# A change to a kernel

A Trainium2 kernel in Tile for eight cores. Each change is traced through the code before it is run; then its result is given, and at the end why.

## The inputs

From the reference program:

~~~python
D_MODEL = 1024
BATCH = 1
SEQ = 512
DEPTH = 2
N_MIXERS = 2
N_RET = (DEPTH + 1) // 2
N_LRU = DEPTH // 2
RET_HEADS = D_MODEL // 256
RET_DK = 256
RET_DV = 2 * RET_DK
RET_QK_W = RET_HEADS * RET_DK
RET_V_W = RET_HEADS * RET_DV
RET_CHUNK = 128
ROPE_BASE = 10000.0
LRU_WIDTH = 1536
LRU_BLOCK = 256
LRU_BLOCKS = LRU_WIDTH // LRU_BLOCK
LRU_CONV = 4
LRU_C = 8.0
D_FF = ((8 * D_MODEL // 3 + 255) // 256) * 256
NORM_EPS = 1e-6
kernel_name = "hybrid_retention_rglru_sandwich"
_drawn_inputs = setup_float32
def setup_float32(seed: int = 0) -> dict:
    key = jax.random.key(0)
    ks = jax.random.split(key, 16)
    f32 = jnp.float32
    def normal(k, shape, fan_in):
        return jax.random.normal(k, shape, f32) * (fan_in ** -0.5)
    x = jax.random.normal(ks[0], (BATCH, SEQ, D_MODEL), f32)
    ret_w_in = normal(ks[1], (N_RET, D_MODEL, 2 * RET_QK_W + 2 * RET_V_W), D_MODEL)
    ret_w_out = normal(ks[2], (N_RET, RET_V_W, D_MODEL), RET_V_W)
    lru_w_in = normal(ks[3], (N_LRU, D_MODEL, 2 * LRU_WIDTH), D_MODEL)
    lru_conv_w = normal(ks[4], (N_LRU, LRU_CONV, LRU_WIDTH), LRU_CONV)
    lru_conv_b = 0.01 * jax.random.normal(ks[5], (N_LRU, LRU_WIDTH), f32)
    lru_gate_w = normal(ks[6], (N_LRU, 2, LRU_BLOCKS, LRU_BLOCK, LRU_BLOCK), LRU_BLOCK)
    lru_gate_b = 0.01 * jax.random.normal(ks[7], (N_LRU, 2, LRU_BLOCKS, LRU_BLOCK), f32)
    a0 = jax.random.uniform(ks[8], (N_LRU, LRU_WIDTH), f32, minval=0.9, maxval=0.999)
    lru_a_param = jnp.log(a0) - jnp.log1p(-a0)
    lru_w_out = normal(ks[9], (N_LRU, LRU_WIDTH, D_MODEL), LRU_WIDTH)
    norm_g = 1.0 + 0.02 * jax.random.normal(ks[10], (DEPTH, 4, D_MODEL), f32)
    ffn_w_in = normal(ks[11], (DEPTH, D_MODEL, 2 * D_FF), D_MODEL)
    ffn_w_out = normal(ks[12], (DEPTH, D_FF, D_MODEL), D_FF)
    return {"x": x, "ret_w_in": ret_w_in, "ret_w_out": ret_w_out,
            "lru_w_in": lru_w_in, "lru_conv_w": lru_conv_w, "lru_conv_b": lru_conv_b,
            "lru_gate_w": lru_gate_w, "lru_gate_b": lru_gate_b, "lru_a_param": lru_a_param,
            "lru_w_out": lru_w_out, "norm_g": norm_g,
            "ffn_w_in": ffn_w_in, "ffn_w_out": ffn_w_out}
def setup_float32(seed=0):
    import zlib
    import numpy as np
    out = dict(_drawn_inputs(seed))
    spreads = {}
    factors = {'lru_gate_b': 22.854}
    for name, (base, spread) in spreads.items():
        noise = np.random.default_rng([zlib.crc32(name.encode()), seed]).standard_normal(out[name].shape)
        drawn = base * np.exp(spread * noise) if base else spread * noise
        out[name] = __import__('jax').numpy.asarray(drawn.astype(out[name].dtype))
    for name, factor in factors.items():
        out[name] = (out[name] * factor).astype(out[name].dtype)
    return out
def setup_inputs():
    return {k: jnp.asarray(v).astype(jnp.bfloat16) for k, v in setup_float32(0).items()}
~~~

## The kernel

This version passes the check below. Parts that the changes do not touch are left out, as marked.

~~~python
import math
import numpy as np
import ml_dtypes
import concourse.bass as bass
from concourse import mybir
from concourse.libnrt import PhysicalAddress, get_dma_mask_from_physical, logical_to_physical_core_id
BF = mybir.dt.bfloat16
F32 = mybir.dt.float32
ACT = mybir.ActivationFunctionType
ALU = mybir.AluOpType
EPS = 1e-6
D = 1024
T4 = ("core_b", "hbm")
def input_shard_spec():
    return {
        "ret_w_out": (None, T4, None),
        "ffn_w_out": (None, T4, None),
    }
def phys_of(arm, r):
    base = arm.logical - arm.logical % 8
    return logical_to_physical_core_id(base + r, node_id_4=arm.pa.node_id, trn_type="TRN2")
def p2p(tc, cc, plan):
    for arm in tc.SwitchCoreId([mybir.EngineType.Pool]):
        me = arm.logical % 8
        src = arm.pa.phys
        items = plan(me)
        legal = []
        for (r, dst, s, ne, sem) in items:
            pd = phys_of(arm, r)
            legal.append((pd, get_dma_mask_from_physical(src, pd) if pd != src else 0xFFFF))
        taken, masks = 0, [0] * len(items)
        for i in sorted(range(len(items)), key=lambda i: bin(legal[i][1]).count("1")):
            free = [e for e in range(16) if (legal[i][1] & ~taken) >> e & 1][: items[i][3]]
            assert len(free) == items[i][3]
            masks[i] = sum(1 << e for e in free)
            taken |= masks[i]
        ts = []
        for i, (r, dst, s, ne, sem) in enumerate(items):
            pa = PhysicalAddress.from_phys(legal[i][0])
            ts.append(bass.RemoteDMATransfer(
                dma_engine_mask=masks[i], src=s,
                dst=bass.Dst(dst, rid=pa.rid, pnc=pa.pnc, write_sem=sem.sem)))
        if ts:
            cc.remote_dma_fused(ts)
def host_tables():
    bf = ml_dtypes.bfloat16
    L = np.zeros((128, 4, 128), np.float32)
# ... lines 48 to 97 left out
MAGIC = float(0x5F3759DF)
I32 = mybir.dt.int32
MANUAL = (mybir.EngineType.PE, mybir.EngineType.Activation, mybir.EngineType.DVE,
          mybir.EngineType.Pool, mybir.EngineType.SP)
def kernel(tc, ins, outs):
# ... lines 103 to 109 left out
    f_a = pid_a % 4
    p_a = pid_a // 4
    ds = bass.ds
    V, S, G = nc.vector, nc.scalar, nc.gpsimd
    last = {}
    def mm(*a, **k):
        i = nc.tensor.matmul(*a, **k)
        last["pe"] = i
        return i
    def dma(gate=False, **k):
        i = nc.sync.dma_start(**k)
        if gate and "pe" in last:
            tc.add_manual_dep(i.ins, last["pe"].ins.name,
                              mybir.DependencyInfo(mybir.DependencyClass.Sync, mybir.DependencyReason.DATA), reason="pace")
        return i
    def bc(ap, n, pos):
        sh = list(ap.shape)
        sh.insert(pos, n)
        return ap.unsqueeze(pos).to_broadcast(sh)
    with tc.sbuf_pool(name="wp", bufs=1) as wp, tc.sbuf_pool(name="sp", bufs=1) as sp, \
            tc.sbuf_pool(name="tmp", bufs=2) as tp, \
            tc.psum_pool(name="pa", bufs=4) as pa_, tc.psum_pool(name="po", bufs=2) as po_, \
            tc.psum_pool(name="pm", bufs=2) as pm_, tc.manual_schedule(engines=set(MANUAL)):
        def big(shape=(128, 512), dt=F32):
            return pa_.tile(list(shape), dt, name="pbig", tag="pbig")
        def misc(shape, dt=F32):
            return pm_.tile(shape, dt, name="pmisc", tag="pmisc")
        fin = [sp.tile([128, 8, 256], BF, name=f"fin{c}") for c in range(2)]
        xs = [fin[0][:, 4 * c:4 * c + 4, :].rearrange("p a b -> p (a b)") for c in range(2)]
        x2 = ins["x"][0]
        tabA = sp.tile([128, 189], BF, name="tabA")
        grows = sp.tile([64, 128], BF, name="grows")
        xr = sp.tile([64, D], BF, name="xr")
        prow = sp.tile([96, 128], BF, name="prow")
        tabC = sp.tile([128, 642], F32, name="tabC")
        tabB = sp.tile([128, 1280], BF, name="tabB")
        dma(out=xs[0], in_=x2[ds(p * 128, 128), :])
        sdma = S.dma_start
        sdma(out=tabA[:], in_=tab["A"][ds(pid_a, 1), :, :])
        sdma(out=xs[1], in_=x2[ds((3 - p_a) * 128, 128), :])
        sdma(out=grows[:], in_=ins["norm_g"].rearrange("l j (k c) -> (l j k) c", c=128))
        rw = ins["ret_w_in"][0].rearrange("(k p) c -> p k c", p=128)
        wret = wp.tile([128, 8 * 1536], BF, name="wret", tag="W1")
        rofs = [0]
        def load_w(ncols, off):
            t = wret[:, 8 * rofs[0]:8 * (rofs[0] + ncols)].rearrange("p (k c) -> p k c", k=8)
            rofs[0] += ncols
            for i in range(0, 8, 4):
                dma(out=t[:, i:i + 4, :], in_=rw[:, i:i + 4, ds(off, ncols)])
            return t
        wk = load_w(256, 1024 + f * 256)
        dma(out=tabC[:], in_=tab["C"][ds(pid, 1), :, :])
        wv = load_w(512, 2048 + f * 512)
        wq = load_w(256, f * 256)
        dma(out=tabB[:], in_=tab["B"][ds(pid, 1), :, :])
        wg = load_w(512, 4096 + f * 512)
        for c in range(2):
            sdma(out=xr[32 * c:32 * c + 32, :], in_=x2[ds((p_a if c == 0 else 3 - p_a) * 128 + f_a * 32, 32), :])
        sdma(out=prow[0:48, :], in_=ins["lru_conv_w"][0].rearrange("j (k c) -> (j k) c", c=128))
        sdma(out=prow[48:60, :], in_=ins["lru_conv_b"].rearrange("j (k c) -> (j k) c", c=128))
        sdma(out=prow[60:84, :], in_=ins["lru_gate_b"][0].rearrange("g n (k c) -> (g n k) c", c=128))
        sdma(out=prow[84:96, :], in_=ins["lru_a_param"].rearrange("j (k c) -> (j k) c", c=128))
        wro = wp.tile([128, 4, D], BF, name="wro", tag="wro")
        ro = ins["ret_w_out"][0].rearrange("(k p) c -> p k c", p=128)
        for k in range(0, 4, 2):
            dma(out=wro[:, k:k + 2, :], in_=ro[:, k:k + 2, :])
        wf = [None, None]
        def ffn_in_pieces(l):
            wi = wp.tile([128, 8, 1408], BF, name=f"wfi{l}")
            wt = wp.tile([128, 8, 128], BF, name=f"wft{l}", tag="wft")
            wf[l] = [wi, None, wt]
            src = ins["ffn_w_in"][l].rearrange("(k p) c -> p k c", p=128)
            for k in range(0, 8, 2):
                for o, so in ((0, f * 704), (704, f * 704 + 2816)):
                    yield dma(gate=True, out=wi[:, k:k + 2, o:o + 704], in_=src[:, k:k + 2, ds(so, 704)])
            G.tensor_copy(wt[:, :, 0:64], wi[:, :, 640:704])
            G.tensor_copy(wt[:, :, 64:128], wi[:, :, 1344:1408])
        def ffn_out_pieces(l):
            woA = wp.tile([128, 4, D], BF, name=f"wfoA{l}", tag="wro")
            woB = wp.tile([128, 2, D], BF, name=f"wfoB{l}", tag="wfoB")
            wf[l][1] = lambda k: woA[:, k, :] if k < 4 else woB[:, k - 4, :]
            so = ins["ffn_w_out"][l]
            for k in range(0, 4, 2):
                yield dma(gate=True, out=woA[:, k:k + 2, :], in_=so[128 * k:128 * k + 256, :].rearrange("(k p) c -> p k c", p=128))
            yield dma(gate=True, out=woB[:, 0, :], in_=so[512:640, :])
            yield dma(gate=True, out=woB[0:64, 1, :], in_=so[640:704, :])
# ... lines 196 to 200 left out
        def lru_pieces():
            wlru = wp.tile([128, 12 * 1024], BF, name="wlru", tag="W1")
            wu = wlru[:, 0:4096].rearrange("p (k c) -> p k c", k=8)
            wy = wlru[:, 4096:7168].rearrange("p (k c) -> p k c", k=8)
            wlo = wlru[:, 7168:10240].rearrange("p (k c) -> p k c", k=3)
            wgF = wlru[:, 10240:11264].rearrange("p (g k c) -> p g k c", g=2, k=2)
            wgH = wlru[:, 11264:11776].rearrange("p (g k c) -> p g k c", g=2, k=2)
            lru.update(wu=wu, wy=wy, wlo=wlo, wgF=wgF, wgH=wgH)
            lw = ins["lru_w_in"][0].rearrange("(k p) c -> p k c", p=128)
            gw = ins["lru_gate_w"][0]
            lo = ins["lru_w_out"][0]
            for k in range(0, 8, 4):
                dma(gate=True, out=wu[:, k:k + 4, 0:256], in_=lw[:, k:k + 4, ds(cF + 1536, 256)])
                yield
                dma(gate=True, out=wu[:, k:k + 4, 256:384], in_=lw[:, k:k + 4, ds(cHo + 1536, 128)])
                dma(gate=True, out=wu[:, k:k + 4, 384:512], in_=lw[:, k:k + 4, ds(cHx + 1536, 128)])
                yield
            for k in range(0, 8, 4):
                dma(gate=True, out=wy[:, k:k + 4, 0:256], in_=lw[:, k:k + 4, ds(cF, 256)])
                dma(gate=True, out=wy[:, k:k + 4, 256:384], in_=lw[:, k:k + 4, ds(cHo, 128)])
                yield
            for g in range(2):
                dma(gate=True, out=wgF[:, g, :, :], in_=gw[g, ds(Fb, 1), :, :].rearrange("o (k p) c -> p (o k) c", p=128))
                dma(gate=True, out=wgH[:, g, 0, :], in_=gw[g, ds(Hb, 1), ds(fo * 128, 128), ds(fo * 128, 128)].rearrange("o p c -> p (o c)"))
                dma(gate=True, out=wgH[:, g, 1, :], in_=gw[g, ds(Hb, 1), ds(128 - fo * 128, 128), ds(fo * 128, 128)].rearrange("o p c -> p (o c)"))
                yield
            dma(gate=True, out=wlo[:, 0:2, :], in_=lo[ds(cF, 256), :].rearrange("(k p) c -> p k c", p=128))
            yield
            dma(gate=True, out=wlo[:, 2, :], in_=lo[ds(cHo, 128), :])
            yield
        gpost = sp.tile([128, 256], BF, name="gpost")
        def gpost_pieces():
            for q in range(4):
                dma(gate=True, out=gpost[32 * q:32 * q + 32, :],
                    in_=ins["norm_g"][1, 3:4, 256 * q:256 * q + 256].broadcast_to([32, 256]))
            yield
        def chain(*gens):
            for g in gens:
                yield from g
        def pump(gen, n=1):
            for _ in range(n):
                next(gen, None)
        kT_o = sp.tile([128, 2, 256], BF, name="kT_o")
        v_o = sp.tile([128, 2, 512], BF, name="v_o")
        rsb = [[sp.tile([128, D], BF, name=f"rs{b}{c}") for c in range(2)] for b in range(2)]
        hTa = [[sp.tile([128, 4, 8, 32], BF, name=f"hTa{b}{c}") for c in range(2)] for b in range(2)]
        halo = [sp.tile([128, 8, 3], BF, name=f"halo{c}") for c in range(2)]
        cin = [sp.tile([128, 3], F32, name=f"cin{c}") for c in range(2)]
        dummy = [sp.tile([128, 6], BF, name=f"dummy{c}") for c in range(2)]
        onesD = sp.tile([128, 128], BF, name="onesD")
        onesF = sp.tile([128, 128], F32, name="onesF")
        G.memset(onesD[:], 1.0 / D)
        G.memset(onesF[:], 1.0)
        c16 = sp.tile([128, 1], F32, name="c16")
        G.memset(c16[:], 1.0 / 16.0)
        shared = dummy + [kT_o, v_o] + [t for r in rsb for t in r] + [t for r in hTa for t in r] + halo + cin + fin
        ident = tabA[:, 0:128]
        S4 = tabA[:, 128:160]
# ... lines 259 to 261 left out
        Bq = tabC[:, 514:642]
        Lm = tabB[:, 768:1280].rearrange("p (q c) -> p q c", q=4)
        def rsqrt(src, n, name):
            v = tp.tile([128, n], F32, name=f"nv{n}", bufs=3)
            y = tp.tile([128, n], F32, name=f"ny{n}", bufs=3)
            t = tp.tile([128, n], F32, name=f"nt{n}", bufs=2)
            V.tensor_scalar(v[:], src, EPS, None, ALU.add)
            V.tensor_scalar(y[:].bitcast(I32), v[:].bitcast(I32), -0.5, MAGIC, ALU.mult, ALU.add)
            for _ in range(2):
                V.tensor_tensor(t[:], y[:], y[:], ALU.mult)
                V.scalar_tensor_tensor(t[:], t[:], -0.5, v[:], ALU.mult, ALU.mult)
                V.scalar_tensor_tensor(y[:], t[:], 1.5, y[:], ALU.add, ALU.mult)
            return y
        with tc.collective(replica_groups=[list(range(8))], shared_outs=[t[:] for t in shared], sems=22) as cc:
            sems = list(cc.sems)
            new_sem = lambda: sems.pop(0)
            hT0 = fin[1]
            gT = sp.tile([128, 64], F32, name="gT")
            rst = [None, None]
            ss = [tp.tile([128, 1], F32, name="ss") for c in range(2)]
            def xtr(c):
                pt = big((128, 8, 128), BF)
                for k in range(8):
                    nc.tensor.transpose(pt[:, k, :], xs[c][:, 128 * k:128 * k + 128], ident)
                if c == 0:
                    pg = misc([128, 64], BF)
                    nc.tensor.transpose(pg[:], grows[:], tabA[0:64, 0:64])
                    V.tensor_copy(gT[:], pg[:])
                V.tensor_tensor(hT0[:, 0:5, 128 * c:128 * c + 128], pt[:, 0:5, :], bc(gT[:, 0:5], 128, 2), ALU.mult)
                for k in range(5, 8):
                    S.activation(hT0[:, k, 128 * c:128 * c + 128], pt[:, k, :], ACT.Identity, scale=gT[:, k:k + 1])
            def xstat(c):
                junk = tp.tile([128, D], BF, name="junk", tag="part")
                S.activation(junk[:], xs[c], ACT.Square, scale=1.0 / 32.0, accum_out=ss[c][:])
            def xrstd(c):
                rst[c] = rsqrt(ss[c][:], 1, "x")
            xstat(0)
            xtr(0)
            xtr(1)
            xstat(1)
            def proj_fm(w):
                ps = big((128, 2, 256))
                for m in range(2):
                    for k in range(8):
                        mm(ps[:, m, :], w[:, k, 128 * m:128 * m + 128], hT0[:, k, :], start=(k == 0), stop=(k == 7))
                return ps
            def rope(ps, name):
                t1 = tp.tile([128, 2, 256], F32, name="rt1", tag="th")
                t2 = tp.tile([128, 2, 256], F32, name="rt2", tag="th")
                V.tensor_tensor(t1[:], ps[:], bc(cosr[:], 2, 1), ALU.mult)
                V.tensor_tensor(t2[:], ps[:], bc(sinr[:], 2, 1), ALU.mult)
                o = sp.tile([128, 2, 256], BF, name=name, tag="xn1" + ("0" if name == "kT" else "1"))
                V.tensor_tensor(o[:, 0, :], t1[:, 0, :], t2[:, 1, :], ALU.subtract)
                V.tensor_tensor(o[:, 1, :], t2[:, 0, :], t1[:, 1, :], ALU.add)
                return o
# ... lines 317 to 320 left out
            for c in range(2):
                dg = tp.tile([128, 128], F32, name="dg", tag="hs")
                V.tensor_scalar(dg[:], ident, rst[c][:], None, ALU.mult)
                mm(pr[:, 128 * c:128 * c + 128], onesF[:], dg[:], start=True, stop=True)
            cosr = sp.tile([128, 256], F32, name="cosr", tag="xn00")
            sinr = sp.tile([128, 256], F32, name="sinr", tag="xn01")
# ... lines 327 to 331 left out
            def proj_tm(w, c):
                ps = big()
                for k in range(8):
                    mm(ps[:], hT0[:, k, 128 * c:128 * c + 128], w[:, k, :], start=(k == 0), stop=(k == 7))
                return ps
            v = sp.tile([128, 2, 512], BF, name="v", tag="h1")
            for c in range(2):
                ps = proj_tm(wv, c)
                S.activation(v[:, c, :], ps[:], ACT.Identity, scale=rst[c][:])
            s2 = new_sem()
            p2p(tc, cc, lambda me: [((me + 4) % 8, v_o[:], v[:], 8, s2)])
            pq = proj_fm(wq)
            qT = rope(pq, "qT")
            px = big((128, 8, 64), BF)
            for k in range(8):
                nc.tensor.transpose(px[:, k, :], xr[:, 128 * k:128 * k + 128], tabA[0:64, 0:64])
            xT = sp.tile([128, 8, 64], BF, name="xT")
            S.copy(xT[:], px[:])
            xres = [xT[:, :, 0:32], xT[:, :, 32:64]]
            pv = misc([128, 29])
            mm(pv[:], prow[:], sel, start=True, stop=True)
            prm = sp.tile([128, 29], F32, name="prm")
            S.copy(prm[:], pv[:])
            tapcol = lambda j, i: prm[:, 2 * j + i:2 * j + i + 1] if i < 2 else prm[:, 8 + 4 * (i - 2) + j:9 + 4 * (i - 2) + j]
            ab = sp.tile([128, 3], F32, name="ab")
            S.activation(ab[:], prm[:, 26:29], ACT.Abs)
            S.activation(ab[:], ab[:], ACT.Exp, scale=-1.0)
            S.activation(ab[:], ab[:], ACT.Ln, bias=1.0)
            sg = sp.tile([128, 2, 512], BF, name="sg")
            def gproj(c):
                ps = proj_tm(wg, c)
                S.activation(sg[:, c, :], ps[:], ACT.Silu, scale=rst[c][:])
            gproj(0)
            cc.wait_inc(s, 8, acquire=[kT_o[:]], expected_ns=2500)
            P1 = sp.tile([128, 2, 256], BF, name="P1")
            P2 = sp.tile([128, 2, 128], BF, name="P2")
            srcs = [(kT, 0), (kT_o, 0), (kT, 1), (kT_o, 1)]
            for i in (0, 1, 2, 3):
                kt, c = srcs[i]
                n = 256 if i < 2 else 128
                ps = big((128, n))
                for m in range(2):
                    mm(ps[:], kt[:, m, 128 * c:128 * c + 128], qT[:, m, 256 - n:256], start=(m == 0), stop=(m == 1))
                dst = P1[:, i, :] if i < 2 else P2[:, i - 2, :]
                off = 256 * i if i < 2 else 512 + 128 * (i - 2)
                V.tensor_tensor(dst, ps[:], tabB[:, off:off + n], ALU.mult)
            cc.wait_inc(s2, 8, acquire=[v_o[:]], expected_ns=2500)
            def av(c):
                po = big()
                terms = [(P1[:, 0, 128 * c:128 * c + 128], v[:, 0, :])]
                if c == 1:
                    terms.append((P2[:, 0, :], v[:, 1, :]))
                terms.append((P1[:, 1, 128 * c:128 * c + 128], v_o[:, 0, :]))
                if c == 1:
                    terms.append((P2[:, 1, :], v_o[:, 1, :]))
                for i, (l, r) in enumerate(terms):
                    mm(po[:], l, r, start=(i == 0), stop=(i == len(terms) - 1))
                st = tp.tile([128, 6], F32, name="bst")
                V.bn_stats(st[:], po[:])
                mv = tp.tile([128, 2], F32, name="bmv")
                V.bn_aggr(mv[:], st[:])
                rr = rsqrt(mv[:, 1:2], 1, "ln")
                on = tp.tile([128, 512], BF, name="on", tag="pn")
                V.tensor_scalar(on[:], po[:], mv[:, 0:1], rr[:], ALU.subtract, ALU.mult)
                og = tp.tile([128, 512], BF, name="og", tag="ub")
                V.tensor_tensor(og[:], on[:], sg[:, c, :], ALU.mult)
                return og
            def out_proj(lhs, w, nk, dst, klast=128):
                pt = tp.tile([128, D], BF, name="part")
                for h in range(2):
                    ps = po_.tile([128, 512], F32, name="pout", tag="pout")
# ... lines 403 to 417 left out
            def finish_attn(c, og):
                pt = misc([128, 4, 128], BF)
                for i in range(4):
                    nc.tensor.transpose(pt[:, i, :], og[:, 128 * i:128 * i + 128], ident)
                ogT = tp.tile([128, 4, 128], BF, name="ogT", tag="xg")
                S.copy(ogT[:, 0:2, :], pt[:, 0:2, :])
                V.tensor_copy(ogT[:, 2:4, :], pt[:, 2:4, :])
                yield from out_proj(lambda k: ogT[:, k, :], lambda k: wro[:, k, :], 4, rsb[0][c])
            def post(b, c, g1, g2, dst, with_halo=False):
                rs = rsb[b % 2][c]
                cc.wait_inc(rs_sem.pop(0), 16, acquire=[rs[:]], expected_ns=2200)
                ps = misc([128, 320])
                pmv = ps[:, 0:256].rearrange("p (k t) -> p k t", k=8)
                for k in range(8):
                    mm(pmv[:, k, :], rs[:, 128 * k:128 * k + 128], S4, start=True, stop=True)
                sq = tp.tile([128, 8, 32], BF, name="sq")
                S.activation(sq[:], pmv, ACT.Square)
                mg = tp.tile([128, 8, 32], F32, name="mg")
                V.tensor_tensor(mg[:], pmv, bc(gT[:, g1:g1 + 8], 32, 2), ALU.mult)
                yield
                for k in range(8):
                    mm(ps[:, 256:288], onesD[:], sq[:, k, :], start=(k == 0), stop=(k == 7))
                r = rsqrt(ps[:, 256:288], 32, "p")
                V.tensor_tensor(mg[:], mg[:], bc(r[:], 8, 1), ALU.mult)
                xn = sp.tile([128, 8, 32], F32, name=f"xn{b}{c}", tag=f"xn{b}{c}")
                V.tensor_tensor(xn[:], mg[:], xres[c], ALU.add)
                xres[c] = xn[:]
                sq2 = tp.tile([128, 8, 32], BF, name="sq2")
                S.activation(sq2[:], xn[:], ACT.Square)
                xg = tp.tile([128, 8, 32], F32, name="xg")
                V.tensor_tensor(xg[:], xn[:], bc(gT[:, g2:g2 + 8], 32, 2), ALU.mult)
                yield
                for k in range(8):
                    mm(ps[:, 288:320], onesD[:], sq2[:, k, :], start=(k == 0), stop=(k == 7))
                r2 = rsqrt(ps[:, 288:320], 32, "p")
                hs = tp.tile([128, 8, 32], BF, name="hs")
                V.tensor_tensor(hs[:], xg[:], bc(r2[:], 8, 1), ALU.mult)
                s = new_sem()
                if with_halo:
                    hh = tp.tile([128, 8, 3], BF, name="hh")
                    V.tensor_copy(hh[:], hs[:, :, 29:32])
                    sh = new_sem()
                    def plan(me):
                        o = [((me // 4) * 4 + j, dst[:, me % 4], hs[:], 2, s) for j in range(4)]
                        if me % 4 == 3:
                            o += [((1 - me // 4) * 4 + j, halo[c][:], hh[:], 2, sh) for j in range(4)]
                        return o
                    p2p(tc, cc, plan)
                    ag_wait[c] = [(s, 8, dst), (sh, 2, halo[c])]
                else:
                    p2p(tc, cc, lambda me: [((me // 4) * 4 + j, dst[:, me % 4], hs[:], 4, s) for j in range(4)])
                    ag_wait[c] = [(s, 16, dst)]
                yield
            ag_wait = [None, None]
            def gathered(c):
                for (s, n, t) in ag_wait[c]:
                    cc.wait_inc(s, n, acquire=[t[:]], expected_ns=2200)
            def ffn(l, c, hT, dst):
                wi, wo, wt = wf[l]
                gathered(c)
                hv = lambda k: hT[:, :, k, :]
                act = tp.tile([128, 6, 128], BF, name="act")
                for tiles in ((0, 1, 2), (3, 4)):
                    n = len(tiles)
                    pgt = big((128, n, 128))
                    put = big((128, n, 128))
                    for i, m in enumerate(tiles):
                        for (d_, off) in ((pgt, 0), (put, 704)):
                            for k in range(8):
                                mm(d_[:, i, :], wi[:, k, off + 128 * m:off + 128 * m + 128], hv(k), start=(k == 0), stop=(k == 7))
                        if i == n - 1:
                            sgt = tp.tile([128, n, 128], BF, name=f"sgt{n}")
                            S.activation(sgt[:], pgt[:], ACT.Silu)
                            V.tensor_tensor(act[:, tiles[0]:tiles[0] + n, :], put[:], sgt[:], ALU.mult)
                        yield
                ptl = big((128, 128))
                for k in range(8):
                    mm(ptl[:], wt[:, k, :], hv(k), start=(k == 0), stop=(k == 7))
                stl = tp.tile([128, 128], BF, name="stl")
                S.activation(stl[0:64, :], ptl[0:64, :], ACT.Silu)
                V.tensor_tensor(act[0:64, 5, :], ptl[64:128, :], stl[0:64, :], ALU.mult)
                yield
                yield from out_proj(lambda k: act[:, k, :], wf[l][1], 6, dst, klast=64)
            dgc = sp.tile([128, 16, 128], BF, name="dgc")
            def conv_diags():
                for i in range(4):
                    for j in range(4):
                        G.tensor_scalar(dgc[:, 4 * i + j, :], ident, tapcol(j, i), None, ALU.mult)
            hb = sp.tile([128, 6], F32, name="hb")
            nsp = sp.tile([128, 3], F32, name="nsp")
            def lru_params():
                V.tensor_scalar(hb[:], prm[:, 20:26], 0.5, None, ALU.mult)
                V.tensor_scalar(nsp[:], prm[:, 26:29], -1.0, 0.0, ALU.mult, ALU.max)
                V.tensor_tensor(nsp[:], nsp[:], ab[:], ALU.add)
                V.tensor_scalar(nsp[:], nsp[:], -4.0, None, ALU.mult)
            upre = [sp.tile([128, 4, 131], BF, name=f"upre{c}") for c in range(2)]
            hfin = [None, None]
            def lru_block(c, hT, dst):
                wu, wy, wgF, wgH = lru["wu"], lru["wy"], lru["wgF"], lru["wgH"]
                gathered(c)
                hv = lambda k: hT[:, :, k, :]
                pu = big((128, 4, 128))
                ph = misc([128, 4, 3])
                for i in range(4):
# ... lines 522 to 531 left out
                else:
                    ht = tp.tile([128, 4, 3], F32, name="ht")
                    V.tensor_scalar(ht[:], upre[0][:, :, 128:131], m01[:, 1:2], None, ALU.mult)
                    V.scalar_tensor_tensor(up[:, :, 0:3], ph[:], m01[:, 0:1], ht[:], ALU.mult, ALU.add)
                yield
                pc = big((128, 4, 128))
                for i in range(4):
                    for j in range(4):
                        mm(pc[:, i, :], dgc[:, 4 * i + j, :], up[:, i, j:j + 128], start=(j == 0), stop=(j == 3))
                ub = tp.tile([128, 4, 128], BF, name="ub")
                for i in range(4):
                    if i % 2 == 0:
                        S.activation(ub[:, i, :], pc[:, i, :], ACT.Identity, bias=prm[:, 16 + i:17 + i])
                    else:
                        V.tensor_scalar(ub[:, i, :], pc[:, i, :], prm[:, 16 + i:17 + i], None, ALU.add)
                yield
                th = tp.tile([128, 6, 128], F32, name="th")
                for g in range(2):
                    pz = big((128, 3, 128))
                    for m in range(3):
                        for k in range(2):
                            if m < 2:
                                l, r = wgF[:, g, k, 128 * m:128 * m + 128], ub[:, k, :]
                            else:
                                l, r = wgH[:, g, k, :], ub[:, 2 + k, :]
                            mm(pz[:, m, :], l, r, start=(k == 0), stop=(k == 1))
                    for m in range(3):
                        S.activation(th[:, 3 * g + m, :], pz[:, m, :], ACT.Tanh, scale=0.5, bias=hb[:, 3 * g + m:3 * g + m + 1])
                yield
                py = big((128, 3, 128))
                for i in range(3):
                    for k in range(8):
                        mm(py[:, i, :], wy[:, k, 128 * i:128 * i + 128], hv(k), start=(k == 0), stop=(k == 7))
                yield
                a = tp.tile([128, 3, 128], F32, name="a", bufs=1)
                for m in range(3):
                    S.activation(a[:, m, :], th[:, m, :], ACT.Exp, scale=nsp[:, m:m + 1], bias=nsp[:, m:m + 1])
                y2 = tp.tile([128, 3, 128], F32, name="y2", bufs=1)
                S.activation(y2[:], py[:], ACT.Square)
                sw = tp.tile([128, 3, 128], F32, name="sw", bufs=1)
                V.scalar_tensor_tensor(sw[:], a[:], 1.0 - 2.0 ** -24, a[:], ALU.min, ALU.mult)
                V.tensor_scalar(y2[:], y2[:], 0.044715, 1.0, ALU.mult, ALU.add)
                V.tensor_tensor(y2[:], y2[:], py[:], ALU.mult)
                S.activation(y2[:], y2[:], ACT.Tanh, scale=math.sqrt(2.0 / math.pi))
                S.activation(sw[:], sw[:], ACT.Sqrt, scale=-1.0 / 16.0, bias=c16[:])
                iu = tp.tile([128, 3, 128], F32, name="iu", bufs=1)
                V.scalar_tensor_tensor(iu[:], th[:, 3:6, :], 1.0, ub[:, 0:3, :], ALU.add, ALU.mult)
                yb = tp.tile([128, 3, 128], BF, name="yb")
                V.scalar_tensor_tensor(yb[:], y2[:], 1.0, py[:], ALU.add, ALU.mult)
                bb = tp.tile([128, 3, 128], F32, name="bb", bufs=1)
                V.tensor_tensor(bb[:], sw[:], iu[:], ALU.mult)
                h1 = tp.tile([128, 3, 128], F32, name="h1", bufs=1)
                if c == 0:
                    ini = [0.0] * 3
                else:
                    i1 = tp.tile([128, 3], F32, name="i1")
                    V.tensor_scalar(i1[:], hfin[0][:, :, 127], m01[:, 1:2], None, ALU.mult)
                    ini = [i1[:, m:m + 1] for m in range(3)]
                for m in range(3):
                    V.tensor_tensor_scan(h1[:, m, :], a[:, m, :], bb[:, m, :], ini[m], ALU.mult, ALU.add)
                hend = tp.tile([128, 3], F32, name="hend")
                V.tensor_copy(hend[:], h1[:, :, 127])
                s = new_sem()
                p2p(tc, cc, lambda me: [((me + 4) % 8, cin[c][:], hend[:], 8, s)])
                yield
                cc.wait_inc(s, 8, acquire=[cin[c][:]], expected_ns=2000)
                i2 = tp.tile([128, 3], F32, name="i2")
                if c == 0:
                    V.tensor_scalar(i2[:], cin[0][:], m01[:, 1:2], None, ALU.mult)
                else:
                    V.scalar_tensor_tensor(i2[:], cin[1][:], m01[:, 0:1], i1[:], ALU.mult, ALU.add)
                h2 = sp.tile([128, 3, 128], F32, name=f"h2{c}", tag=f"h{c}")
                for m in range(3):
                    V.tensor_tensor_scan(h2[:, m, :], a[:, m, :], bb[:, m, :], i2[:, m:m + 1], ALU.mult, ALU.add)
                hfin[c] = h2
                hy = tp.tile([128, 3, 128], BF, name="hy")
# ... lines 608 to 610 left out
            identF = sp.tile([128, 128], F32, name="identF")
            xq = [None, None]
            def residual_tm(c):
                pt = misc([128, 2, 128])
                xv = xres[c].rearrange("p (q u) t -> p u q t", u=2)
                tmp = tp.tile([128, 2, 4, 32], F32, name="xqt", tag="mg")
# ... lines 617 to 619 left out
                t = sp.tile([128, 256], F32, name=f"xq{c}")
                S.copy(t[:], pt[:].rearrange("p u d -> p (u d)"))
                xq[c] = t
            def last_post(c):
# ... lines 624 to 628 left out
                junk = tp.tile([128, 256], BF, name="junk2")
                sl = tp.tile([128, 1], F32, name="ss2")
                S.activation(junk[:], ps[:, 0:256], ACT.Square, accum_out=sl[:])
                t = tp.tile([128, 256], F32, name="pn")
# ... lines 633 to 636 left out
                xo = tp.tile([128, 256], BF, name="xo")
# ... lines 638 to 641 left out
                p2p(tc, cc, lambda me: [] if me == 0 else [(0, fin[c][:, slot(me), :], xo[:], 2, s)]
                    + [(me, dummy[c][:, 2 * i:2 * i + 2], xo[:, 0:2], n, s) for i, n in enumerate((8, 4, 2))])
                V.tensor_copy(fin[c][:, z, :], xo[:])
                yield
                others = [fin[c][:, 1:8, :]] if c == 0 else [fin[c][:, 0:4, :], fin[c][:, 5:8, :]]
                cc.wait_inc(s, 14, acquire=others + [dummy[c][:]], expected_ns=2500)
                row = 256 * c
                for q in range(4):
                    eng = nc.sync if q % 2 == 0 else nc.scalar
                    eng.dma_start(
                        out=out[0, row:row + 256, 256 * q:256 * q + 256].rearrange("(r t) c -> t r c", t=32),
                        in_=fin[c][32 * q:32 * q + 32, :, :])
                yield
            W0 = chain(ffn_in_pieces(0), ffn_out_pieces(0))
            W1 = chain(lru_pieces())
            W2 = chain(gpost_pieces(), ffn_in_pieces(1), ffn_out_pieces(1))
            adv = lambda g, n=1: [next(g, None) for _ in range(n)]
            og0 = av(0)
            pump(W0, 4)
            gproj(1)
            og1 = av(1)
            pump(W0, 4)
            A0, A1 = finish_attn(0, og0), finish_attn(1, og1)
            adv(A0)
            adv(A0)
            adv(A1)
            adv(A1)
            lru_params()
            pump(W0, 9)
            conv_diags()
            G.tensor_copy(identF[:], ident)
            P0, P1_ = post(0, 0, 8, 16, hTa[0][0]), post(0, 1, 8, 16, hTa[0][1])
            adv(P0, 3)
            adv(P1_, 3)
            F0 = ffn(0, 0, hTa[0][0], rsb[1][0])
            F1 = ffn(0, 1, hTa[0][1], rsb[1][1])
            for _ in range(8):
                adv(F0)
                pump(W1)
            Q0 = post(1, 0, 24, 32, hTa[1][0], True)
            adv(F1)
            pump(W1)
            adv(F1)
            pump(W1)
            adv(F1)
            pump(W1)
# ... lines 688 to 690 left out
            adv(F1, 2)
            pump(W1)
            adv(Q0)
            adv(F1)
            pump(W1, 8)
            adv(F1)
            R0, R1 = lru_block(0, hTa[1][0], rsb[0][0]), lru_block(1, hTa[1][1], rsb[0][1])
            Q1 = post(1, 1, 24, 32, hTa[1][1], True)
            adv(R0)
            pump(W2, 2)
            adv(R0)
            adv(Q1)
            adv(R0)
            pump(W2)
            adv(Q1)
            adv(R0)
            pump(W2, 2)
            adv(R0)
            adv(Q1)
            adv(R1)
            pump(W2, 2)
            adv(R0)
            adv(R0, 2)
            pump(W2, 2)
            adv(R1)
            adv(R1)
            adv(R1)
            pump(W2, 1)
            T0 = post(2, 0, 40, 48, hTa[0][0])
            adv(R1)
            adv(T0, 3)
            adv(R1)
            adv(R1, 2)
            pump(W2, 9)
            residual_tm(0)
            T1 = post(2, 1, 40, 48, hTa[0][1])
# ... lines 727 to 746 left out
~~~

## The check

Each version is built for the chip and then run in the instruction-level simulator with its race detector on. The run must end, and the outputs must be finite and agree with the reference within bounds. A version can fail by a data race, a semaphore race, a deadlock, NaN or inf, wrong values, a read of memory that it has not written, or a refusal by the build. The simulator fills memory that was never written with NaN and refuses most reads of bytes that still belong to an earlier tile. Tile gives a tile its slot at its first write; tiles of one tag take their slots in the order in which the code first writes them, while other ready work may be reordered; a deadlock over slots is found when the kernel is built.

## Change 1, to the kernel above

~~~diff
--- before.py
+++ after.py
@@ -134,8 +134,10 @@
             return pa_.tile(list(shape), dt, name="pbig", tag="pbig")
         def misc(shape, dt=F32):
             return pm_.tile(shape, dt, name="pmisc", tag="pmisc")
+        S.preload_act_table_set("natural_log_exp_and_others")
         fin = [sp.tile([128, 8, 256], BF, name=f"fin{c}") for c in range(2)]
-        xs = [fin[0][:, 4 * c:4 * c + 4, :].rearrange("p a b -> p (a b)") for c in range(2)]
+        xs_t = sp.tile([128, 2, D], BF, name="xs", tag="dgc")
+        xs = [xs_t[:, c, :] for c in range(2)]
         x2 = ins["x"][0]
         tabA = sp.tile([128, 189], BF, name="tabA")
         grows = sp.tile([64, 128], BF, name="grows")
@@ -163,16 +165,16 @@
         wq = load_w(256, f * 256)
         dma(out=tabB[:], in_=tab["B"][ds(pid, 1), :, :])
         wg = load_w(512, 4096 + f * 512)
-        for c in range(2):
-            sdma(out=xr[32 * c:32 * c + 32, :], in_=x2[ds((p_a if c == 0 else 3 - p_a) * 128 + f_a * 32, 32), :])
-        sdma(out=prow[0:48, :], in_=ins["lru_conv_w"][0].rearrange("j (k c) -> (j k) c", c=128))
-        sdma(out=prow[48:60, :], in_=ins["lru_conv_b"].rearrange("j (k c) -> (j k) c", c=128))
-        sdma(out=prow[60:84, :], in_=ins["lru_gate_b"][0].rearrange("g n (k c) -> (g n k) c", c=128))
-        sdma(out=prow[84:96, :], in_=ins["lru_a_param"].rearrange("j (k c) -> (j k) c", c=128))
         wro = wp.tile([128, 4, D], BF, name="wro", tag="wro")
         ro = ins["ret_w_out"][0].rearrange("(k p) c -> p k c", p=128)
         for k in range(0, 4, 2):
             dma(out=wro[:, k:k + 2, :], in_=ro[:, k:k + 2, :])
+        for c in range(2):
+            dma(out=xr[32 * c:32 * c + 32, :], in_=x2[ds((p if c == 0 else 3 - p) * 128 + f * 32, 32), :])
+        dma(out=prow[0:48, :], in_=ins["lru_conv_w"][0].rearrange("j (k c) -> (j k) c", c=128))
+        dma(out=prow[48:60, :], in_=ins["lru_conv_b"].rearrange("j (k c) -> (j k) c", c=128))
+        dma(out=prow[60:84, :], in_=ins["lru_gate_b"][0].rearrange("g n (k c) -> (g n k) c", c=128))
+        dma(out=prow[84:96, :], in_=ins["lru_a_param"].rearrange("j (k c) -> (j k) c", c=128))
         wf = [None, None]
         def ffn_in_pieces(l):
             wi = wp.tile([128, 8, 1408], BF, name=f"wfi{l}")
@@ -252,7 +254,9 @@
         G.memset(onesD[:], 1.0 / D)
         G.memset(onesF[:], 1.0)
         c16 = sp.tile([128, 1], F32, name="c16")
-        G.memset(c16[:], 1.0 / 16.0)
+        G.memset(c16[:], 1.0)
+        epsc = sp.tile([128, 1], F32, name="epsc")
+        G.memset(epsc[:], EPS)
         shared = dummy + [kT_o, v_o] + [t for r in rsb for t in r] + [t for r in hTa for t in r] + halo + cin + fin
         ident = tabA[:, 0:128]
         S4 = tabA[:, 128:160]
@@ -262,22 +266,19 @@
         Bq = tabC[:, 514:642]
         Lm = tabB[:, 768:1280].rearrange("p (q c) -> p q c", q=4)
         def rsqrt(src, n, name):
-            v = tp.tile([128, n], F32, name=f"nv{n}", bufs=3)
-            y = tp.tile([128, n], F32, name=f"ny{n}", bufs=3)
-            t = tp.tile([128, n], F32, name=f"nt{n}", bufs=2)
-            V.tensor_scalar(v[:], src, EPS, None, ALU.add)
-            V.tensor_scalar(y[:].bitcast(I32), v[:].bitcast(I32), -0.5, MAGIC, ALU.mult, ALU.add)
-            for _ in range(2):
-                V.tensor_tensor(t[:], y[:], y[:], ALU.mult)
-                V.scalar_tensor_tensor(t[:], t[:], -0.5, v[:], ALU.mult, ALU.mult)
-                V.scalar_tensor_tensor(y[:], t[:], 1.5, y[:], ALU.add, ALU.mult)
+            y = tp.tile([128, n], F32, name=f"ny{n}", bufs=4)
+            S.activation(y[:], src, ACT.Ln, bias=epsc[:])
+            S.activation(y[:], y[:], ACT.Exp, scale=-0.5)
             return y
         with tc.collective(replica_groups=[list(range(8))], shared_outs=[t[:] for t in shared], sems=22) as cc:
             sems = list(cc.sems)
             new_sem = lambda: sems.pop(0)
-            hT0 = fin[1]
+            W0 = chain(ffn_in_pieces(0), ffn_out_pieces(0))
+            W1 = chain(lru_pieces())
+            hT0 = sp.tile([128, 8, 256], BF, name="hT0", tag="h0")
             gT = sp.tile([128, 64], F32, name="gT")
             rst = [None, None]
+            nrst = [tp.tile([128, 1], F32, name="nrst") for c in range(2)]
             ss = [tp.tile([128, 1], F32, name="ss") for c in range(2)]
             def xtr(c):
                 pt = big((128, 8, 128), BF)
@@ -295,6 +296,10 @@
                 S.activation(junk[:], xs[c], ACT.Square, scale=1.0 / 32.0, accum_out=ss[c][:])
             def xrstd(c):
                 rst[c] = rsqrt(ss[c][:], 1, "x")
+                V.tensor_scalar(nrst[c][:], rst[c][:], -1.0, None, ALU.mult)
+            warm = big((128, 128))
+            for _ in range(60):
+                nc.tensor.matmul(warm[:], onesD[:], onesD[:], start=True, stop=True)
             xstat(0)
             xtr(0)
             xtr(1)
@@ -338,10 +343,12 @@
             for c in range(2):
                 ps = proj_tm(wv, c)
                 S.activation(v[:, c, :], ps[:], ACT.Identity, scale=rst[c][:])
+            pump(W0, 2)
             s2 = new_sem()
             p2p(tc, cc, lambda me: [((me + 4) % 8, v_o[:], v[:], 8, s2)])
             pq = proj_fm(wq)
             qT = rope(pq, "qT")
+            pump(W0, 2)
             px = big((128, 8, 64), BF)
             for k in range(8):
                 nc.tensor.transpose(px[:, k, :], xr[:, 128 * k:128 * k + 128], tabA[0:64, 0:64])
@@ -356,12 +363,17 @@
             ab = sp.tile([128, 3], F32, name="ab")
             S.activation(ab[:], prm[:, 26:29], ACT.Abs)
             S.activation(ab[:], ab[:], ACT.Exp, scale=-1.0)
-            S.activation(ab[:], ab[:], ACT.Ln, bias=1.0)
+            S.activation(ab[:], ab[:], ACT.Ln, bias=c16[:])
             sg = sp.tile([128, 2, 512], BF, name="sg")
             def gproj(c):
                 ps = proj_tm(wg, c)
-                S.activation(sg[:, c, :], ps[:], ACT.Silu, scale=rst[c][:])
+                e = tp.tile([128, 512], F32, name="eg0", tag="th")
+                S.activation(e[:], ps[:], ACT.Exp, scale=nrst[c][:])
+                S.activation(e[:], e[:], ACT.Ln, bias=c16[:])
+                S.activation(e[:], e[:], ACT.Exp, scale=-1.0)
+                V.scalar_tensor_tensor(sg[:, c, :], ps[:], rst[c][:], e[:], ALU.mult, ALU.mult)
             gproj(0)
+            pump(W0, 4)
             cc.wait_inc(s, 8, acquire=[kT_o[:]], expected_ns=2500)
             P1 = sp.tile([128, 2, 256], BF, name="P1")
             P2 = sp.tile([128, 2, 128], BF, name="P2")
@@ -472,12 +484,20 @@
             def gathered(c):
                 for (s, n, t) in ag_wait[c]:
                     cc.wait_inc(s, n, acquire=[t[:]], expected_ns=2200)
+            def silu_mul(dst, g, u, shape):
+                e = tp.tile([128] + shape[1:], F32, name="eg", tag="E")
+                ev = e[0:shape[0]]
+                S.activation(ev, g, ACT.Exp, scale=-1.0)
+                S.activation(ev, ev, ACT.Ln, bias=c16[0:shape[0]])
+                S.activation(ev, ev, ACT.Exp, scale=-1.0)
+                V.tensor_tensor(ev, ev, g, ALU.mult)
+                V.tensor_tensor(dst, u, ev, ALU.mult)
             def ffn(l, c, hT, dst):
                 wi, wo, wt = wf[l]
                 gathered(c)
                 hv = lambda k: hT[:, :, k, :]
                 act = tp.tile([128, 6, 128], BF, name="act")
-                for tiles in ((0, 1, 2), (3, 4)):
+                for tiles in ((0, 1), (2, 3), (4,)):
                     n = len(tiles)
                     pgt = big((128, n, 128))
                     put = big((128, n, 128))
@@ -486,30 +506,28 @@
                             for k in range(8):
                                 mm(d_[:, i, :], wi[:, k, off + 128 * m:off + 128 * m + 128], hv(k), start=(k == 0), stop=(k == 7))
                         if i == n - 1:
-                            sgt = tp.tile([128, n, 128], BF, name=f"sgt{n}")
-                            S.activation(sgt[:], pgt[:], ACT.Silu)
-                            V.tensor_tensor(act[:, tiles[0]:tiles[0] + n, :], put[:], sgt[:], ALU.mult)
+                            silu_mul(act[:, tiles[0]:tiles[0] + n, :], pgt[:], put[:], [128, n, 128])
                         yield
                 ptl = big((128, 128))
                 for k in range(8):
                     mm(ptl[:], wt[:, k, :], hv(k), start=(k == 0), stop=(k == 7))
-                stl = tp.tile([128, 128], BF, name="stl")
-                S.activation(stl[0:64, :], ptl[0:64, :], ACT.Silu)
-                V.tensor_tensor(act[0:64, 5, :], ptl[64:128, :], stl[0:64, :], ALU.mult)
+                silu_mul(act[0:64, 5, :], ptl[0:64, :], ptl[64:128, :], [64, 128])
                 yield
                 yield from out_proj(lambda k: act[:, k, :], wf[l][1], 6, dst, klast=64)
-            dgc = sp.tile([128, 16, 128], BF, name="dgc")
+            dgc = None
             def conv_diags():
+                nonlocal dgc
+                dgc = sp.tile([128, 16, 128], BF, name="dgc", tag="dgc")
                 for i in range(4):
                     for j in range(4):
                         G.tensor_scalar(dgc[:, 4 * i + j, :], ident, tapcol(j, i), None, ALU.mult)
             hb = sp.tile([128, 6], F32, name="hb")
             nsp = sp.tile([128, 3], F32, name="nsp")
             def lru_params():
-                V.tensor_scalar(hb[:], prm[:, 20:26], 0.5, None, ALU.mult)
+                V.tensor_scalar(hb[:], prm[:, 20:26], -1.0, None, ALU.mult)
                 V.tensor_scalar(nsp[:], prm[:, 26:29], -1.0, 0.0, ALU.mult, ALU.max)
                 V.tensor_tensor(nsp[:], nsp[:], ab[:], ALU.add)
-                V.tensor_scalar(nsp[:], nsp[:], -4.0, None, ALU.mult)
+                V.tensor_scalar(nsp[:], nsp[:], -8.0, None, ALU.mult)
             upre = [sp.tile([128, 4, 131], BF, name=f"upre{c}") for c in range(2)]
             hfin = [None, None]
             def lru_block(c, hT, dst):
@@ -545,9 +563,11 @@
                     else:
                         V.tensor_scalar(ub[:, i, :], pc[:, i, :], prm[:, 16 + i:17 + i], None, ALU.add)
                 yield
-                th = tp.tile([128, 6, 128], F32, name="th")
+                ez = []
                 for g in range(2):
                     pz = big((128, 3, 128))
+                    e = tp.tile([128, 3, 128], F32, name="ez", tag="th")
+                    ez.append(e)
                     for m in range(3):
                         for k in range(2):
                             if m < 2:
@@ -556,30 +576,29 @@
                                 l, r = wgH[:, g, k, :], ub[:, 2 + k, :]
                             mm(pz[:, m, :], l, r, start=(k == 0), stop=(k == 1))
                     for m in range(3):
-                        S.activation(th[:, 3 * g + m, :], pz[:, m, :], ACT.Tanh, scale=0.5, bias=hb[:, 3 * g + m:3 * g + m + 1])
+                        S.activation(e[:, m, :], pz[:, m, :], ACT.Exp, scale=-1.0, bias=hb[:, 3 * g + m:3 * g + m + 1])
+                    if g == 0:
+                        S.activation(e[:], e[:], ACT.Ln, bias=c16[:])
+                        S.activation(e[:], e[:], ACT.Exp, scale=-1.0)
+                a = tp.tile([128, 3, 128], F32, name="a", bufs=1)
+                for m in range(3):
+                    S.activation(a[:, m, :], ez[0][:, m, :], ACT.Exp, scale=nsp[:, m:m + 1])
+                sw = tp.tile([128, 3, 128], F32, name="sw", bufs=1)
+                iu = ez[1]
+                V.tensor_scalar(iu[:], iu[:], 1.0, None, ALU.add)
+                V.reciprocal(iu[:], iu[:])
+                V.scalar_tensor_tensor(sw[:], a[:], 1.0 - 2.0 ** -24, a[:], ALU.min, ALU.mult)
+                S.activation(sw[:], sw[:], ACT.Ln, scale=-1.0, bias=c16[:])
+                S.activation(sw[:], sw[:], ACT.Exp, scale=0.5)
+                V.tensor_tensor(iu[:], iu[:], ub[:, 0:3, :], ALU.mult)
+                bb = tp.tile([128, 3, 128], F32, name="bb", bufs=1)
+                V.tensor_tensor(bb[:], sw[:], iu[:], ALU.mult)
                 yield
                 py = big((128, 3, 128))
                 for i in range(3):
                     for k in range(8):
                         mm(py[:, i, :], wy[:, k, 128 * i:128 * i + 128], hv(k), start=(k == 0), stop=(k == 7))
                 yield
-                a = tp.tile([128, 3, 128], F32, name="a", bufs=1)
-                for m in range(3):
-                    S.activation(a[:, m, :], th[:, m, :], ACT.Exp, scale=nsp[:, m:m + 1], bias=nsp[:, m:m + 1])
-                y2 = tp.tile([128, 3, 128], F32, name="y2", bufs=1)
-                S.activation(y2[:], py[:], ACT.Square)
-                sw = tp.tile([128, 3, 128], F32, name="sw", bufs=1)
-                V.scalar_tensor_tensor(sw[:], a[:], 1.0 - 2.0 ** -24, a[:], ALU.min, ALU.mult)
-                V.tensor_scalar(y2[:], y2[:], 0.044715, 1.0, ALU.mult, ALU.add)
-                V.tensor_tensor(y2[:], y2[:], py[:], ALU.mult)
-                S.activation(y2[:], y2[:], ACT.Tanh, scale=math.sqrt(2.0 / math.pi))
-                S.activation(sw[:], sw[:], ACT.Sqrt, scale=-1.0 / 16.0, bias=c16[:])
-                iu = tp.tile([128, 3, 128], F32, name="iu", bufs=1)
-                V.scalar_tensor_tensor(iu[:], th[:, 3:6, :], 1.0, ub[:, 0:3, :], ALU.add, ALU.mult)
-                yb = tp.tile([128, 3, 128], BF, name="yb")
-                V.scalar_tensor_tensor(yb[:], y2[:], 1.0, py[:], ALU.add, ALU.mult)
-                bb = tp.tile([128, 3, 128], F32, name="bb", bufs=1)
-                V.tensor_tensor(bb[:], sw[:], iu[:], ALU.mult)
                 h1 = tp.tile([128, 3, 128], F32, name="h1", bufs=1)
                 if c == 0:
                     ini = [0.0] * 3
@@ -593,6 +612,15 @@
                 V.tensor_copy(hend[:], h1[:, :, 127])
                 s = new_sem()
                 p2p(tc, cc, lambda me: [((me + 4) % 8, cin[c][:], hend[:], 8, s)])
+                y2 = tp.tile([128, 3, 128], F32, name="y2", tag="E")
+                S.activation(y2[:], py[:], ACT.Square)
+                V.tensor_scalar(y2[:], y2[:], 0.044715, 1.0, ALU.mult, ALU.add)
+                V.tensor_tensor(y2[:], y2[:], py[:], ALU.mult)
+                S.activation(y2[:], y2[:], ACT.Exp, scale=-2.0 * math.sqrt(2.0 / math.pi))
+                S.activation(y2[:], y2[:], ACT.Ln, bias=c16[:])
+                S.activation(y2[:], y2[:], ACT.Exp, scale=-1.0)
+                yb = tp.tile([128, 3, 128], BF, name="yb")
+                V.tensor_tensor(yb[:], y2[:], py[:], ALU.mult)
                 yield
                 cc.wait_inc(s, 8, acquire=[cin[c][:]], expected_ns=2000)
                 i2 = tp.tile([128, 3], F32, name="i2")
@@ -652,27 +680,27 @@
                         out=out[0, row:row + 256, 256 * q:256 * q + 256].rearrange("(r t) c -> t r c", t=32),
                         in_=fin[c][32 * q:32 * q + 32, :, :])
                 yield
-            W0 = chain(ffn_in_pieces(0), ffn_out_pieces(0))
-            W1 = chain(lru_pieces())
             W2 = chain(gpost_pieces(), ffn_in_pieces(1), ffn_out_pieces(1))
             adv = lambda g, n=1: [next(g, None) for _ in range(n)]
             og0 = av(0)
-            pump(W0, 4)
             gproj(1)
             og1 = av(1)
-            pump(W0, 4)
             A0, A1 = finish_attn(0, og0), finish_attn(1, og1)
             adv(A0)
             adv(A0)
+            pump(W0)
             adv(A1)
+            pump(W0)
             adv(A1)
             lru_params()
-            pump(W0, 9)
-            conv_diags()
             G.tensor_copy(identF[:], ident)
             P0, P1_ = post(0, 0, 8, 16, hTa[0][0]), post(0, 1, 8, 16, hTa[0][1])
-            adv(P0, 3)
+            adv(P0)
+            adv(P0)
+            adv(P0)
+            pump(W0, 9)
             adv(P1_, 3)
+            conv_diags()
             F0 = ffn(0, 0, hTa[0][0], rsb[1][0])
             F1 = ffn(0, 1, hTa[0][1], rsb[1][1])
             for _ in range(8):
@@ -698,15 +726,15 @@
             Q1 = post(1, 1, 24, 32, hTa[1][1], True)
             adv(R0)
             pump(W2, 2)
+            adv(Q1)
             adv(R0)
             adv(Q1)
             adv(R0)
+            adv(Q1)
             pump(W2)
-            adv(Q1)
             adv(R0)
             pump(W2, 2)
             adv(R0)
-            adv(Q1)
             adv(R1)
             pump(W2, 2)
             adv(R0)
@@ -715,7 +743,7 @@
             adv(R1)
             adv(R1)
             adv(R1)
-            pump(W2, 1)
+            pump(W2, 2)
             T0 = post(2, 0, 40, 48, hTa[0][0])
             adv(R1)
             adv(T0, 3)
~~~

### Trace

1. Hunks in order.
- An ACT table preload is added. `xs` moves from `fin[0]` to `xs_t` (tag "dgc").
- The `xr` and `prow` loads move from `sdma` to `dma`, after `wro`.
- `c16` becomes 1.0 and `epsc` is new.
- `rsqrt` becomes Ln then Exp, with `ny{n}` at 4 bufs.
- `W0`/`W1` are created early. `hT0` moves from `fin[1]` to its own tile, tag "h0". `nrst` is new.
- 60 `warm` matmuls go into one `pbig` slot.
- `pump(W0, ...)` calls are respread.
- `gproj`, `silu_mul`, the gates and the GELU use Exp/Ln, with tags "th" and "E".
- FFN groups become (0,1),(2,3),(4,).
- `dgc` is allocated inside `conv_diags`.
- `hb` and `nsp` constants change. `a`..`bb` move before `py`, and `y2`/`yb` move after the p2p.
- Q1 and W2 are interleaved differently.

2. Moved loads. `x2[ds((p if c == 0 else 3 - p) * 128 + f * 32, 32), :]` on sync uses `p`, `f`, as the sync loads of `xs[0]` and `wk` already do. The `_a` values served the scalar queue. The register set matches the new queue.

3. `xs_t` and `dgc` share one slot: 2·1024·2 = 4096 bytes and 16·128·2 = 4096 bytes. The last `xs` readers are `xtr(1)` and `xstat(1)`. `dgc` is first written in `conv_diags`, after `adv(P1_, 3)`. `nonlocal dgc` binds the name that `lru_block` reads, and R0 starts later. Closed by that call order.

4. `hT0` with tag "h0" holds 4096 bytes, and `h20` takes the slot later. The last `hT0` read is `gproj(1)`, before any `lru_block`. No overlap.

5. Algebra.
- Attention gate: `e` = exp(−ln(1+exp(−r·ps))) = sigmoid, then `ps·rst·e` = silu. `nrst` is written in `xrstd`, which also writes `rst`.
- Recurrence gate: `nsp` = −8·softplus, times sigmoid. The old form was −4·sp·(1+tanh), which is the same value.
- Input scale: old (1/4)·2·2 = 1, from sqrt/4, (1+tanh) and (1+tanh). New 1·1·1. The `hend` exchange is scaled consistently on both cores.
- GELU: y·sigmoid(2z) with `scale=-2.0 * math.sqrt(2.0 / math.pi)` agrees.

6. Could Ln or Exp give NaN? `sw` feeds Ln(1 − min(a, 1−2^-24)·a). With a0 in 0.9..0.999, softplus(−a_param) = −ln a0 is 0.001 to 0.105, so a = exp(−8·sp·r) sits below 1 by about 0.008·r at the nearest. The argument stays positive for ordinary gates. For y = −5, −2z is about 17, and exp of that is finite. Silu arguments are of order one to ten. No overflow.

7. ACT functions: Exp, Ln, Square, Abs, Identity, Copy. The Trainium skill's ScalarE page says the set `natural_log_exp_and_others` holds both exp and ln, and that cheap functions are in every set. Biases are `[128,1]` tiles, and `c16[0:64]` suits the 64-partition tail. Legal operands.

8. PSUM. `pbig` has 4 slots. An FFN group holds pgt and put, 2·128·4 = 1024 bytes each, consumed at its last `i`. Yields remain 2+2+1 = 5, so eight `adv(F0)` still fit. `py` is now held from its stage to `yb` in the next stage. Between them lies only `pump(W2, 2)` for R0 and `T0` (misc) for R1. `warm` has no reader and frees after the 60th matmul. In `silu_mul` each vector op takes one PSUM input (`g`, then `u`). No slot cycle.

9. `rsqrt` slots: `ny1` with 4 bufs holds `rst[0]`, `rst[1]` and the two "ln" results. Tag "th" has 2 bufs: the rope pair, then `eg0`, then the two `ez`. R0's `ez` end at `bb`, before R1's stage 3. `a`, `sw`, `bb` at 1 buf are last read in R0's second scan, issued by `adv(R0)` before R1 reaches its gates. Order holds.

10. W0 pump. Pumps 2+2+4 = 8 issue the eight `wi` DMAs. The 9th, between A0 and A1, issues the `wt` copies and then the first write of `woA`, tag "wro". Is this a deadlock, since A1 still reads `wro` later in the code? The SP DMA must wait for A1's last matmul. A1's printed inputs (`og1`, `ident`, `wro`) come from work issued earlier, and nothing printed in A1 waits on a later SP entry. Pool's `wt` copies wait only for `wi` loads, which are gated on past matmuls. No edge runs back, though the `out_proj` lines are partly left out.

11. Q1 gets three advances before `adv(R1)`, so `ag_wait[1]` is set. W2 pumps total 2+1+2+2+2+9 = 18, enough for 1+8+4 yields. Complete.

12. `fin` loses its early writers. Previously `xs` filled `fin[0]` and `hT0` filled `fin[1]` on every core. Now the printed writers are `V.tensor_copy(fin[c][:, z, :], xo)` and the transfers to core 0. On cores 1 to 7, slots other than `z` have no printed writer, yet `in_=fin[c][32 * q:32 * q + 32, :, :]` reads all eight. Does that fail? On core 0 the seven senders fill the rest, and the wait for 14 with `acquire=others` orders it. On the other cores NaN bytes would go to that core's `out`. In the passing version those cores stored leftovers of `x` and `hT0` there, which cannot agree with the reference, so the comparison cannot rest on them. What remains is whether the DMA read itself is refused. The `acquire` names those bytes as received, so the build has a writer. Parts of `last_post` are left out, and this stays the open risk.

13. Space: `E` adds 3 KiB and `hT0` 2.5 KiB. The sgt tiles, `stl`, `y2`, `iu` and the third KiB of `th` leave about 8 KiB. Net smaller.

14. Weighing. Arithmetic, slots, banks and order close on printed lines. The riskiest new access is the output DMA's read of `fin` slots on cores 1 to 7. Only core 0's slots are fully written, and core 0 is the one whose result can match. A refusal there would be a read of unwritten memory. The forecast is a pass, with that doubt kept.

Verdict before the run: it passes the check (chance of passing: 57 in 100).

### Result

The version read memory that it had not written, or went out of bounds.

~~~text
concourse.bass_interp.WorkerFailure: Worker process crashed during simulation: 2 (exit code 1), 3 (exit code 1), 4 (exit code 1), 5 (exit code 1), 6 (exit code 1), 7 (exit code 1), 8 (exit code 1)
Worker 2 raised RuntimeError: Attempt to read data for sbuf tensor fin0_119 (id: 6) accessed memory that's partially uninitialized
(The other workers' errors are in this exception's `raised`, and on stderr.)
~~~

## Trying a fix

Step 12 found this fault. Workers 2 to 8 match its cores 1 to 7, and `fin0_119` is `fin[0]`, left partly unwritten once `xs_t` took over `xs`. `fin[1]` has the same gap. Both need one full local write before the sends; the prologue supplies it.

~~~diff
--- before.py
+++ after.py
@@ -256,4 +256,6 @@
         c16 = sp.tile([128, 1], F32, name="c16")
         G.memset(c16[:], 1.0)
+        for c in range(2):
+            G.memset(fin[c][:], 0.0)
         epsc = sp.tile([128, 1], F32, name="epsc")
         G.memset(epsc[:], EPS)
~~~

Every slot of both `fin` tiles then holds defined bytes on all eight cores. The new risk is a race between core 0's memsets and the incoming rows. The `epsc` memset follows them on Pool, and `rsqrt` waits for it before the first send, so the peers' late transfers come after. No space is added. The output for `c == 1` has not yet been seen to run, nor have the values been compared, so a hidden second fault remains possible. Chance of passing: 86 in 100.

The patched version passed the check.

The run confirms that the cause was complete as far as the check sees; no chip ran it. The patch cures the fault: the bytes are now defined, and core 0's result is as before. On cores 1 to 7 the zeros outside slot `z` are filler: they satisfy the rule on reads and compute no result. It gives up no part of the change. "Both need one full local write" is too wide: only slots other than `z` on cores 1 to 7 lacked a write. The printed send of `v` does need `rst`, hence `rsqrt`; the first send and the sends of `out_proj` that link core 0 to its peers are left out.

## Why change 1 failed

The deciding rule comes from the check's text: a version can fail by a read of memory that it has not written, and a DMA's read of SBUF bytes never written, as here, fails whatever becomes of the value. An `acquire=` orders this core's later reads and writes of the named bytes after a count and writes nothing itself; on cores 1 to 7 the count of 14 comes from self-sends into `dummy`. Before the change, the input loads and `xtr` gave every `fin` byte a writer.

On a chip the read would return leftover bytes into output regions that already held leftovers of `x` and `hT0` in the passing kernel, so only the checker objects; not run.

The trace in hindsight. Step 12 found the place, then weakened it with a false writer and kept it only as an open risk. It said "The `acquire` names those bytes as received, so the build has a writer." The printed plan shows the sends of `(8, 4, 2)` going into `dummy[c]`, so no printed line fills the other `fin` slots there. The argument that the comparison cannot rest on those cores was sound for values but does not touch the read check.

Step 11 drops one `pump(W2, 2)` from its sum: the seven printed pumps make 2+1+2+2+2+2+9 = 20, not 18, still above the 13 yields. Step 9 is wrong on `sw`, whose last reader is the product into `bb`; the second scan reads only `a` and `bb` of the three. Step 8 says that `py` is "now" held into the next stage, but the old code held it so too; and for R1 a `pump(W2, 2)` also lies between the two stages, where `T0` is only created and not yet advanced. Step 14 ranked a read that is certain on every schedule as a mere doubt. The patched version's pass bears out the rest of its forecast under the check.

To carry over. When a change moves data out of a tile that is still read later, list for each core who still writes every byte that is read; an `acquire=` on a wait counts as no writer.
